# A change to a kernel

A Trainium2 kernel in Tile. Each change is traced through the code before it is run; then its result is given, and at the end why.

## The inputs

From the reference program:

~~~python
D_MODEL = 2048
BATCH = 1
SEQ = 256
DEPTH = 1
GRID_W = 64
MEM_LEN = 256
ATT_HEAD_DIM = 128
ATT_WIDTH = D_MODEL // 2
ATT_HEADS = ATT_WIDTH // ATT_HEAD_DIM
ATT_KV_HEADS = 2
Q_BLOCK = 128
ROPE_THETA = 10000.0
ML_WIDTH = D_MODEL - ATT_WIDTH
ML_HEADS = 4
ML_V_DIM = ML_WIDTH // ML_HEADS
ML_QK_DIM = ML_V_DIM // 2
ML_CHUNK = 64
MIX_WIDTH = ATT_WIDTH + ML_WIDTH
IN_SPLITS = (ATT_WIDTH, ATT_KV_HEADS * ATT_HEAD_DIM, ATT_KV_HEADS * ATT_HEAD_DIM,
             ML_HEADS * ML_QK_DIM, ML_HEADS * ML_QK_DIM, ML_WIDTH, ML_WIDTH,
             2 * ML_HEADS, 2 * ML_HEADS)
IN_TOTAL = sum(IN_SPLITS)
XA_HEADS = 4
XA_HEAD_DIM = D_MODEL // XA_HEADS
PEER_HEADS = 8
PEER_NKEYS = 128
PEER_EXPERTS = PEER_NKEYS * PEER_NKEYS
PEER_TOPK = 16
PEER_QDIM = 256
PEER_BLOCK = 128
ALPHA = (2.0 * DEPTH) ** 0.25
BETA = (8.0 * DEPTH) ** -0.25
LN_EPS = 1e-5
RMS_EPS = 1e-6
kernel_name = "hybrid_attn_mlstm_peer_encoder"
_first_inputs = setup_inputs
~~~

The reference program's inputs, by name, type and shape:

~~~text
x: float32 [1, 256, 2048]
mem: float32 [1, 256, 2048]
w_in: float32 [1, 2048, 4624]
b_igate: float32 [1, 2, 4]
b_fgate: float32 [1, 2, 4]
att_q_norm: float32 [1, 128]
att_k_norm: float32 [1, 128]
ml_norm: float32 [1, 1024]
w_out: float32 [1, 2048, 2048]
ln1_g: float32 [1, 2048]
ln1_b: float32 [1, 2048]
xa_wq: float32 [1, 2048, 2048]
xa_wk: float32 [1, 2048, 2048]
xa_wv: float32 [1, 2048, 2048]
xa_wo: float32 [1, 2048, 2048]
ln2_g: float32 [1, 2048]
ln2_b: float32 [1, 2048]
peer_wq: float32 [1, 2048, 2048]
peer_subkeys: float32 [1, 8, 2, 128, 128]
peer_u: float32 [1, 16384, 2048]
peer_v: float32 [1, 16384, 2048]
ln3_g: float32 [1, 2048]
ln3_b: float32 [1, 2048]
~~~

## The kernel

This version passes the check below.

~~~python
import math
from collections import deque
from contextlib import ExitStack
import concourse.bass as bass
import concourse.tile as tile
from concourse import mybir
from concourse.masks import make_identity
F32 = mybir.dt.float32
F32R = mybir.dt.float32r
U32 = mybir.dt.uint32
AF = mybir.ActivationFunctionType
ALU = mybir.AluOpType
AX = mybir.AxisListType
P = 128
T = 256
NT = 2
D = 2048
KT = D // P
ALPHA = 2.0 ** 0.25
LN_EPS = 1e-5
RMS_EPS = 1e-6
NEG = -1.0e30
HEADS = 8
NQ = 32
LEAD = 12
def body(tc, x, xT, memT, w_inA, w_inB, b_igate, b_fgate, att_q_norm, att_k_norm, ml_norm, w_out,
         ln1_g, ln1_b, xa_wq, xa_wk, xa_wv, xa_wo, ln2_g, ln2_b, lncol,
         peer_wq, subkeysT, peer_uT, peer_v, ln3_g, ln3_b, cos_t, sin_t, out,
         dbg=None, nq=NQ):
    nc = tc.nc
    V, S, G, PE = nc.vector, nc.scalar, nc.gpsimd, nc.tensor
    dbg = dbg or {}
    def dump(name, ap):
        if name in dbg:
            nc.sync.dma_start(dbg[name], ap)
    ctx = ExitStack()
    def pool(name, bufs=1, space=None, stack=ctx):
        kw = {"space": space} if space is not None else {}
        return stack.enter_context(tc.tile_pool(name=name, bufs=bufs, **kw))
    PS = bass.MemoryType.PSUM
    cp = pool("const")
    opB_p = pool("opB")
    acc_p = pool("acc")
    raw_p = pool("raw", 5)
    hi_p = pool("hi", 3)
    lo_p = pool("lo", 3)
    ps_tp = pool("ps_tp", 2, PS)
    ps_ms = pool("ps_ms", 2, PS)
    ps_pj = pool("ps_pj", 4, PS)
    dram = pool("dram", 1, bass.MemoryType.DRAM)
    def tp_tile(name):
        return ps_tp.tile([P, 512], F32, name=name, tag="tp")
    def ms_tile(name):
        return ps_ms.tile([P, 512], F32, name=name, tag="ms")
    def pj_tile(name):
        return ps_pj.tile([P, 512], F32, name=name, tag="pj")
    def raw_tile(name):
        return raw_p.tile([P, 2048], F32, name=name, tag="raw")
    ident = cp.tile([P, P], F32, name="ident")
    make_identity(nc, ident)
    iota = cp.tile([P, P], F32, name="iota")
    G.iota(iota, [[1, P]], channel_multiplier=0, allow_small_or_imprecise_dtypes=True)
    eps_c = cp.tile([P, 2], F32, name="eps_c")
    G.memset(eps_c[:, 0:1], RMS_EPS)
    G.memset(eps_c[:, 1:2], LN_EPS)
    def copy_on(eng, dst, src):
        if eng == 0:
            S.copy(dst, src)
        else:
            V.tensor_copy(dst, src)
    def split(hi, lo, src):
        S.copy(hi, src)
        V.tensor_tensor(lo, src, hi.bitcast(F32), ALU.subtract)
    def rsqrt(dst, src, scale, eps_ap, tmp_pool, n, nm):
        v = tmp_pool.tile([P, n], F32, name=f"rsv_{nm}", tag=f"rsv{n}")
        t = tmp_pool.tile([P, n], F32, name=f"rst_{nm}", tag=f"rst{n}")
        V.tensor_scalar(v, src, scale, eps_ap, ALU.mult, ALU.add)
        S.activation(t, v, AF.Ln)
        S.activation(dst, t, AF.Exp, scale=-0.5)
        V.tensor_tensor(t, dst, dst, ALU.mult)
        V.tensor_tensor(t, t, v, ALU.mult)
        V.tensor_scalar(t, t, -0.5, 1.5, ALU.mult, ALU.add)
        V.tensor_tensor(dst, dst, t, ALU.mult)
    def new_op(p, nm):
        return (p.tile([P, KT, T], F32R, name=nm + "_h", tag="oph"),
                p.tile([P, KT, T], F32R, name=nm + "_l", tag="opl"))
    def op_chunk(op, src, kg, nm):
        xs = raw_tile(f"{nm}s{kg}")[:, :1024].rearrange("p (k t) -> p k t", k=4)
        nc.sync.dma_start(xs, src[kg])
        hv, lv = op[0][:, kg * 4:kg * 4 + 4, :], op[1][:, kg * 4:kg * 4 + 4, :]
        split(hv, lv, xs)
    def proj_gen(op, w, width, nm, consumer, ps_tile=None, before=None):
        ps = [(ps_tile or pj_tile)(f"{nm}_ps{t}") for t in range(NT)]
        for kg in range(4):
            if before is not None:
                before(kg)
            raw = raw_tile(f"{nm}_r{kg}").rearrange("p (k c) -> p k c", k=4)[:, :, :width]
            nc.sync.dma_start(raw, w[kg])
            for k2 in range(2):
                hi = hi_p.tile([P, 1024], F32R, name=f"{nm}_h{kg}{k2}", tag="hi")
                lo = lo_p.tile([P, 1024], F32R, name=f"{nm}_l{kg}{k2}", tag="lo")
                hv = hi.rearrange("p (k c) -> p k c", k=2)[:, :, :width]
                lv = lo.rearrange("p (k c) -> p k c", k=2)[:, :, :width]
                split(hv, lv, raw[:, 2 * k2:2 * k2 + 2, :])
                for kk in range(2):
                    k = kg * 4 + k2 * 2 + kk
                    st, sp = k == 0, k == KT - 1
                    for t in range(NT):
                        s = slice(t * P, (t + 1) * P)
                        PE.matmul(ps[t][:, :width], op[0][:, k, s], hv[:, kk, :], start=st, stop=False)
                        PE.matmul(ps[t][:, :width], op[1][:, k, s], hv[:, kk, :], start=False, stop=False)
                    for t in range(NT):
                        s = slice(t * P, (t + 1) * P)
                        PE.matmul(ps[t][:, :width], op[0][:, k, s], lv[:, kk, :], start=False, stop=sp)
            if kg == 3:
                consumer(ps)
            yield
    side = deque()
    def step(n):
        while n > 0 and side:
            if next(side[0], "end") == "end":
                side.popleft()
            else:
                n -= 1
    def proj(*a, n=0, **k):
        for _ in proj_gen(*a, **k):
            step(n)
    lnc = cp.tile([P, 4, KT], F32, name="lnc")
    nc.scalar.dma_start(lnc, lncol)
    st1 = ExitStack()
    opA_p = pool("opA", 1, None, st1)
    st2 = ExitStack()
    ap_ = pool("attn", 1, None, st2)
    ap2 = pool("attn2", 2, None, st2)
    xop = new_op(opA_p, "xT")
    csr = raw_tile("csr")
    cs = csr[:, :512].rearrange("p (a n c) -> p a n c", a=2, n=NT)
    grow = csr[:, 512:768].rearrange("p (a c) -> p a c", a=2)
    nc.scalar.dma_start(cs[:, 0], cos_t.rearrange("(n p) c -> p n c", p=P))
    nc.scalar.dma_start(cs[:, 1], sin_t.rearrange("(n p) c -> p n c", p=P))
    nc.scalar.dma_start(grow[:, 0, :], att_q_norm.to_broadcast([P, P]))
    nc.scalar.dma_start(grow[:, 1, :], att_k_norm.to_broadcast([P, P]))
    bgate = ap_.tile([P, 16], F32, name="bgate")
    nc.scalar.dma_start(bgate[:, 0:8], b_igate.rearrange("o a b -> o (a b)").to_broadcast([P, 8]))
    nc.scalar.dma_start(bgate[:, 8:16], b_fgate.rearrange("o a b -> o (a b)").to_broadcast([P, 8]))
    tabc = ap_.tile([P, 2, NT, P], F32, name="tabc")
    tabs = ap_.tile([P, 2, NT, P], F32, name="tabs")
    for w_ in range(2):
        V.tensor_tensor(tabc[:, w_], cs[:, 0], grow[:, w_].unsqueeze(1).to_broadcast([P, NT, P]), ALU.mult)
        for hf in range(2):
            dst = tabs[:, w_].rearrange("p n (g h f) -> p n g h f", g=2, h=2)
            sn = cs[:, 1].rearrange("p n (g h f) -> p n g h f", g=2, h=2)
            gr = grow[:, w_].rearrange("p (g h f) -> p g h f", g=2, h=2)
            for n in range(NT):
                V.tensor_tensor(dst[:, n, :, hf, :], sn[:, n, :, hf, :], gr[:, :, 1 - hf, :], ALU.mult)
    mixop = new_op(opB_p, "mixT")
    hA = acc_p.tile([P, NT, D], F32, name="hA", tag="acc")
    hm = hA[:, :, 0:1024]
    mk = ap_.tile([P, NT, 512], F32, name="mk")
    mva = ap_.tile([P, NT, 4, 257], F32, name="mva")
    so = ap_.tile([P, NT, 1024], F32, name="so")
    gt = ap_.tile([P, NT, 16], F32, name="gt")
    G.memset(mva[:, :, :, 256:257], 1.0)
    def to_hA(c0):
        def f(ps):
            for t in range(NT):
                copy_on(t, hA[:, t, c0:c0 + 512], ps[t])
        return f
    def softmax_rows(sp, p, nblk, scale, nm):
        mx = ap2x.tile([P, nblk], F32, name=f"mx{nm}", tag=f"mx{nblk}")
        ls = ap2x.tile([P, nblk], F32, name=f"ls{nm}", tag=f"ls{nblk}")
        V.tensor_reduce(mx, sp, AX.X, ALU.max)
        V.tensor_scalar(mx, mx, -scale, None, ALU.mult)
        for j in range(nblk):
            S.activation(p[:, j, :], sp[:, j, :], AF.Exp, bias=mx[:, j:j + 1], scale=scale,
                         accum_out=ls[:, j:j + 1])
        V.reciprocal(ls, ls)
        for j in range(nblk):
            V.tensor_scalar(p[:, j, :], p[:, j, :], ls[:, j:j + 1], None, ALU.mult)
    ap2x = ap2
    def rope():
        ss = ap_.tile([P, NT, 10], F32, name="ss")
        for tt in range(NT):
            for h in range(10):
                scr = ap2.tile([P, 256], F32, name=f"sq{tt}{h}", tag="sq")
                S.activation(scr[:, :P], hA[:, tt, h * P:(h + 1) * P], AF.Square,
                             accum_out=ss[:, tt, h:h + 1])
            yield
        rs = ap_.tile([P, NT, 10], F32, name="rs")
        rsqrt(rs.rearrange("p a b -> p (a b)"), ss.rearrange("p a b -> p (a b)"),
              1.0 / P, eps_c[:, 0:1], ap_, 20, "qk")
        for tt in range(NT):
            for h0, nh, w_ in ((8, 2, 1), (0, 4, 0), (4, 4, 0)):
                qv = hA[:, tt, h0 * P:(h0 + nh) * P].rearrange("p (h f) -> p h f", h=nh)
                V.tensor_tensor(qv, qv, rs[:, tt, h0:h0 + nh].unsqueeze(2).to_broadcast([P, nh, P]), ALU.mult)
                t1 = ap2.tile([P, 4, P], F32, name=f"rt1_{tt}{h0}", tag="rt1", bufs=1)[:, :nh]
                t2 = ap2.tile([P, 4, P], F32, name=f"rt2_{tt}{h0}", tag="rt2")[:, :nh]
                q6 = qv.rearrange("p h (g a f) -> p h g a f", g=2, a=2)
                t6 = t2.rearrange("p h (g a f) -> p h g a f", g=2, a=2)
                s6 = tabs[:, w_, tt].rearrange("p (g a f) -> p g a f", g=2, a=2)
                for g_ in range(2):
                    for hf in range(2):
                        G.tensor_tensor(t6[:, :, g_, hf, :], q6[:, :, g_, 1 - hf, :],
                                        s6[:, g_, hf, :].unsqueeze(1).to_broadcast([P, nh, 32]), ALU.mult)
                V.tensor_tensor(t1, qv, tabc[:, w_, tt].unsqueeze(1).to_broadcast([P, nh, P]), ALU.mult)
                V.tensor_tensor(qv, t1, t2, ALU.add)
                yield
    def gqa():
        kT = ap_.tile([P, 2, T], F32, name="kT")
        def heads_T(dst, h0, nm):
            tp = tp_tile(nm)
            for j in range(2):
                for tt in range(NT):
                    PE.transpose(tp[:, j * T + tt * P:j * T + (tt + 1) * P],
                                 hA[:, tt, (h0 + j) * P:(h0 + j + 1) * P], ident)
            V.tensor_copy(dst.rearrange("p a b -> p (a b)"), tp)
        heads_T(kT, 8, "kTtp")
        yield
        scale = P ** -0.5
        for hp in range(4):
            kv = hp // 2
            qT = ap2.tile([P, 2, T], F32, name=f"qT{hp}", tag="qT")
            heads_T(qT, hp * 2, f"qTtp{hp}")
            yield
            pts = []
            for tt in range(NT):
                sp = ms_tile(f"gsp{hp}{tt}")
                for j in range(2):
                    PE.matmul(sp[:, j * T:(j + 1) * T], qT[:, j, tt * P:(tt + 1) * P], kT[:, kv, :],
                              start=True, stop=True)
                p = ap2.tile([P, 2, T], F32, name=f"gp{hp}{tt}", tag=f"gp{tt}", bufs=1)
                softmax_rows(sp.rearrange("p (a b) -> p a b", a=2), p, 2, scale, f"g{hp}{tt}")
                pts.append(p)
                yield
            o = ms_tile(f"go{hp}")
            for j in range(2):
                tp = tp_tile(f"gpt{hp}{j}")
                for sc in range(2):
                    for tt in range(NT):
                        PE.transpose(tp[:, sc * T + tt * P:sc * T + (tt + 1) * P],
                                     pts[tt][:, j, sc * P:(sc + 1) * P], ident)
                pT = ap2.tile([P, 2, T], F32, name=f"gpT{hp}{j}", tag="pT")
                copy_on(j, pT.rearrange("p a b -> p (a b)"), tp)
                for sc in range(2):
                    PE.matmul(o[:, j * T:(j + 1) * T], hA[:, sc, 1280 + kv * P:1280 + (kv + 1) * P],
                              pT[:, sc, :], start=sc == 0, stop=sc == 1)
                yield
            split(mixop[0][:, hp * 2:hp * 2 + 2, :], mixop[1][:, hp * 2:hp * 2 + 2, :],
                     o.rearrange("p (a b) -> p a b", a=2))
    ml = {}
    def mgates():
        V.tensor_tensor(gt, gt, bgate.unsqueeze(1).to_broadcast([P, NT, 16]), ALU.add)
        az = ap_.tile([P, NT, 8], F32, name="az")
        zf = gt[:, :, 8:16]
        S.activation(az, zf, AF.Abs)
        S.activation(az, az, AF.Exp, scale=-1.0)
        S.activation(az, az, AF.Ln, bias=1.0)
        V.scalar_tensor_tensor(zf, zf, 0.0, az, ALU.min, ALU.subtract)
        rows = raw_tile("gate_rows")
        li, lf, b = (rows[:4, i * 512:(i + 1) * 512].rearrange("p (a b) -> p a b", a=2) for i in range(3))
        zz = rows[:4, 1536:1536 + T]
        for dst, c0 in ((li, 0), (lf, 8)):
            tp = tp_tile(f"gtp{c0}")
            for d in range(2):
                for tt in range(NT):
                    PE.transpose(tp[:4, d * T + tt * P:d * T + (tt + 1) * P],
                                 gt[:, tt, c0 + 4 * d:c0 + 4 * d + 4], ident)
            V.tensor_copy(dst.rearrange("p a b -> p (a b)"), tp[:4, :])
        nM = ap_.tile([4, 2, T], F32, name="nM")
        eg = lf
        G.memset(zz, 0.0)
        yield
        def dr(a, d):
            return a[:, d, :] if d == 0 else a[:, d, ::-1]
        for d in range(2):
            V.tensor_tensor_scan(dr(b, d), dr(lf, d), zz, 0.0, ALU.add, ALU.add)
        V.tensor_tensor(li, li, b, ALU.subtract)
        for d in range(2):
            V.tensor_tensor_scan(dr(nM, d), dr(li, d), dr(li, d), 0.0, ALU.max, ALU.max)
        V.tensor_tensor(eg, b, nM, ALU.add)
        S.activation(eg.rearrange("p a b -> p (a b)"), eg.rearrange("p a b -> p (a b)"), AF.Exp, scale=-1.0)
        V.tensor_scalar(nM, nM, -1.0, None, ALU.mult)
        yield
        col = ap_.tile([P, 2, 2, NT, 4], F32, name="gcol")
        tp = tp_tile("gcoltp")
        for q, src in ((0, li), (1, eg)):
            for d in range(2):
                for tt in range(NT):
                    o = ((q * 2 + d) * NT + tt) * 4
                    PE.transpose(tp[:, o:o + 4], src[:, d, tt * P:(tt + 1) * P], ident[:4, :4])
        V.tensor_copy(col.rearrange("p a b c d -> p (a b c d)"), tp[:, :32])
        sel = ap_.tile([4, 4, P], F32, name="sel")
        V.tensor_copy(sel, ident[:4, :4].unsqueeze(2).to_broadcast([4, 4, P]))
        msk = ap_.tile([P, 2, P], F32, name="msk")
        G.memset(msk, 0.0)
        G.affine_select(msk[:, 0, :], msk[:, 0, :], pattern=[[1, P]], compare_op=ALU.is_ge, fill=NEG,
                        base=0, channel_multiplier=-1)
        G.affine_select(msk[:, 1, :], msk[:, 1, :], pattern=[[-1, P]], compare_op=ALU.is_ge, fill=NEG,
                        base=0, channel_multiplier=1)
        ml.update(nM=nM, col=col, sel=sel, msk=msk)
        mss = ap_.tile([P, NT, 4], F32, name="mss")
        ml.update(hm=hm, mss=mss)
        yield
    def mlstm(h):
        nM, col, sel, msk, hm, mss = (ml[k] for k in ("nM", "col", "sel", "msk", "hm", "mss"))
        qkT = ap2.tile([P, 2, T], F32, name=f"mqkT{h}", tag="mqkT")
        tp = tp_tile(f"mqkp{h}")
        for tt in range(NT):
            PE.transpose(tp[:, tt * P:(tt + 1) * P], hA[:, tt, 1536 + h * P:1536 + (h + 1) * P], ident)
            PE.transpose(tp[:, T + tt * P:T + (tt + 1) * P], mk[:, tt, h * P:(h + 1) * P], ident)
        S.copy(qkT.rearrange("p a b -> p (a b)"), tp)
        sT = ms_tile(f"msT{h}")
        for st in range(2):
            PE.matmul(sT[:, st * T:(st + 1) * T], qkT[:, 1, st * P:(st + 1) * P], qkT[:, 0, :],
                      start=True, stop=True)
        sS = ap2.tile([P, 2, T], F32, name=f"msS{h}", tag="msS", bufs=1)
        S.activation(sS.rearrange("p a b -> p (a b)"), sT, AF.Copy, scale=P ** -0.5)
        yield
        W = []
        for d in range(2):
            bc = tp_tile(f"mbc{h}{d}")
            PE.matmul(bc[:, :T], sel[:, h, :], nM[:, d, :], start=True, stop=True)
            dd = ap2.tile([P, 3, P], F32, name=f"mD{h}{d}", tag="mD")
            V.tensor_tensor(dd[:, 0:2, :], bc[:, :T].rearrange("p (a b) -> p a b", a=2),
                            msk[:, d, :].unsqueeze(1).to_broadcast([P, 2, P]), ALU.add)
            for st in range(2):
                S.activation(dd[:, st, :], dd[:, st, :], AF.Exp, bias=col[:, 0, d, st, h:h + 1])
            so_, to_ = (0, 1) if d == 0 else (1, 0)
            S.activation(dd[:, 2, :], bc[:, to_ * P:(to_ + 1) * P], AF.Exp, bias=col[:, 0, d, so_, h:h + 1])
            for st in range(2):
                V.tensor_tensor(dd[:, st, :], sS[:, st, st * P:(st + 1) * P], dd[:, st, :], ALU.mult)
            V.tensor_tensor(dd[:, 2, :], sS[:, so_, to_ * P:(to_ + 1) * P], dd[:, 2, :], ALU.mult)
            W.append(dd)
            yield
        for tt in range(NT):
            ps = []
            for d in range(2):
                o = ms_tile(f"mo{h}{tt}{d}")
                off = (d == 0 and tt == 1) or (d == 1 and tt == 0)
                PE.matmul(o[:, :257], W[d][:, tt, :], mva[:, tt, h, :], start=True, stop=not off)
                if off:
                    PE.matmul(o[:, :257], W[d][:, 2, :], mva[:, 1 - tt, h, :], start=False, stop=True)
                r = ap2.tile([P, 1], F32, name=f"mr{h}{tt}{d}", tag=f"mr{d}")
                V.tensor_tensor(r, o[:, 256:257], col[:, 1, d, tt, h:h + 1], ALU.max)
                V.scalar_tensor_tensor(r, o[:, 256:257], -1.0, r, ALU.mult, ALU.max)
                V.reciprocal(r, r)
                hv = hm[:, tt, h * 256:(h + 1) * 256]
                if d == 0:
                    S.activation(hv, o[:, :256], AF.Copy, scale=r)
                else:
                    V.scalar_tensor_tensor(hv, o[:, :256], r, hv, ALU.mult, ALU.add)
            scr = ap2.tile([P, 256], F32, name=f"msq{h}{tt}", tag="sq")
            S.activation(scr, hv, AF.Square, accum_out=mss[:, tt, h:h + 1])
            yield
    def mlstm_out():
        hm, mss = ml["hm"], ml["mss"]
        rs = ap_.tile([P, NT, 4], F32, name="mrs")
        rsqrt(rs.rearrange("p a b -> p (a b)"), mss.rearrange("p a b -> p (a b)"),
              1.0 / 256, eps_c[:, 0:1], ap_, 8, "ml")
        for tt in range(NT):
            for h in range(4):
                c = slice(h * 256, (h + 1) * 256)
                V.scalar_tensor_tensor(hm[:, tt, c], hm[:, tt, c], rs[:, tt, h:h + 1], so[:, tt, c],
                                       ALU.mult, ALU.mult)
        for kp in range(4):
            tp = tp_tile(f"mltp{kp}")
            for j in range(2):
                for tt in range(NT):
                    k = kp * 2 + j
                    PE.transpose(tp[:, j * T + tt * P:j * T + (tt + 1) * P], hm[:, tt, k * P:(k + 1) * P], ident)
            sl = slice(8 + kp * 2, 10 + kp * 2)
            split(mixop[0][:, sl, :], mixop[1][:, sl, :], tp.rearrange("p (a b) -> p a b", a=2))
    mlrow = raw_tile("mlrow")
    def sig(dst, src):
        S.activation(dst, src, AF.Exp, scale=-1.0)
    def sig2(c):
        for tt in range(NT):
            V.tensor_scalar(so[:, tt, c], so[:, tt, c], 1.0, None, ALU.add)
            V.reciprocal(so[:, tt, c], so[:, tt, c])
            G.tensor_tensor(so[:, tt, c], so[:, tt, c], mlrow[:, c], ALU.mult)
    def c_mk(ps):
        for t in range(NT):
            copy_on(t, mk[:, t, :], ps[t])
    def c_mv(h0):
        def f(ps):
            for t in range(NT):
                copy_on(t, mva[:, t, h0:h0 + 2, 0:256], ps[t].rearrange("p (a b) -> p a b", a=2))
        return f
    def c_g(ps):
        for t in range(NT):
            V.tensor_copy(gt[:, t, :], ps[t][:, 248:264])
        side.append(mgates())
        for t in range(NT):
            sig(so[:, t, 776:1024], ps[t][:, 0:248])
        sig2(slice(776, 1024))
    def c_mo(c0, w):
        def f(ps):
            for t in range(NT):
                sig(so[:, t, c0:c0 + w], ps[t][:, :w])
            sig2(slice(c0, c0 + w))
        return f
    def xchunk(kg):
        op_chunk(xop, xT, kg, "x")
        if kg == 3:
            nc.scalar.dma_start(mlrow[:, :1024], ml_norm.to_broadcast([P, 1024]))
    proj(xop, w_inB[1], 264, "pg", c_g, before=xchunk)
    proj(xop, w_inA[2], 512, "p2", to_hA(1024), n=1)
    proj(xop, w_inA[0], 512, "p0", to_hA(0), n=1)
    proj(xop, w_inA[1], 512, "p1", to_hA(512), n=1)
    side.append(rope())
    side.append(gqa())
    proj(xop, w_inA[3], 512, "p3", to_hA(1536), n=2)
    proj(xop, w_inA[4], 512, "p4", c_mk, n=2)
    proj(xop, w_inA[5], 512, "p5", c_mv(0), n=2)
    side.append(mlstm(0))
    side.append(mlstm(1))
    proj(xop, w_inA[6], 512, "p6", c_mv(2), n=3)
    side.append(mlstm(2))
    side.append(mlstm(3))
    proj(xop, w_inA[7], 512, "p7", c_mo(0, 512), n=4)
    proj(xop, w_inB[0], 264, "p8", c_mo(512, 264), n=4)
    step(1000)
    mlstm_out()
    dump("att_h", mixop[0].bitcast(F32))
    dump("att_l", mixop[1].bitcast(F32))
    st2.close()
    st2 = ExitStack()
    cr_ = pool("cross", 1, None, st2)
    cr2 = pool("cross2", 2, None, st2)
    ap2x = cr2
    res = acc_p.tile([P, NT, D], F32, name="res1", tag="acc")
    for tt in range(NT):
        nc.sync.dma_start(res[:, tt, :], x[0, tt * P:(tt + 1) * P, :])
    def add_res(bn, blk):
        def f(ps):
            c = slice(blk * 512, (blk + 1) * 512)
            for t in range(NT):
                V.scalar_tensor_tensor(res[:, t, c], res[:, t, c], ALPHA, ps[t], ALU.mult, ALU.add)
                V.bn_stats(bn[:, t, blk, :], res[:, t, c])
        return f
    def ln_stats(bn, nm, pl):
        mv = pl.tile([P, NT, 2], F32, name=f"mv{nm}", tag="lnmv")
        rs = pl.tile([P, NT], F32, name=f"lrs{nm}", tag="lnrs")
        nb = pl.tile([P, NT], F32, name=f"lnb{nm}", tag="lnnb")
        for t in range(NT):
            V.bn_aggr(mv[:, t, :], bn[:, t])
        rsqrt(rs, mv[:, :, 1], 1.0, eps_c[:, 1:2], pl, NT, f"ln{nm}")
        V.scalar_tensor_tensor(nb, mv[:, :, 0], -1.0, rs, ALU.mult, ALU.mult)
        return rs, nb, mv
    def ln_to_op(op, bn, li_, nm, pl, pl2):
        rs, nb, mv = ln_stats(bn, nm, pl)
        for blk in range(4):
            c = slice(blk * 512, (blk + 1) * 512)
            S.activation(res[:, 0, c], res[:, 0, c], AF.Identity, bias=nb[:, 0:1], scale=rs[:, 0:1])
            V.tensor_scalar(res[:, 1, c], res[:, 1, c], rs[:, 1:2], nb[:, 1:2], ALU.mult, ALU.add)
            for kp in range(2):
                tp = tp_tile(f"{nm}tp{blk}{kp}")
                tm = pl2.tile([P, 2, T], F32, name=f"{nm}tm{blk}{kp}", tag="lntm")
                k0 = blk * 4 + kp * 2
                for j in range(2):
                    for tt in range(NT):
                        PE.transpose(tp[:, j * T + tt * P:j * T + (tt + 1) * P],
                                     res[:, tt, (k0 + j) * P:(k0 + j + 1) * P], ident)
                for j in range(2):
                    V.tensor_scalar(tm[:, j, :], tp[:, j * T:(j + 1) * T],
                                    lnc[:, 2 * li_, k0 + j:k0 + j + 1], lnc[:, 2 * li_ + 1, k0 + j:k0 + j + 1],
                                    ALU.mult, ALU.add)
                hv, lv = op[0][:, k0:k0 + 2, :], op[1][:, k0:k0 + 2, :]
                S.copy(hv, tm)
                V.tensor_tensor(lv, tm, hv.bitcast(F32), ALU.subtract)
    def ln_res(g_row, b_row, nm):
        gr = raw_tile(f"{nm}g")
        br = raw_tile(f"{nm}b")
        nc.sync.dma_start(gr, g_row.to_broadcast([P, D]))
        nc.sync.dma_start(br, b_row.to_broadcast([P, D]))
        for t in range(NT):
            G.tensor_tensor(res[:, t, :], res[:, t, :], gr, ALU.mult)
            G.tensor_tensor(res[:, t, :], res[:, t, :], br, ALU.add)
    bn1 = cr_.tile([P, NT, 4, 6], F32, name="bn1")
    for blk in range(4):
        proj(mixop, w_out[blk], 512, f"wo{blk}", add_res(bn1, blk))
    x1op = new_op(opB_p, "x1T")
    ln_to_op(x1op, bn1, 0, "l1", cr_, cr2)
    mop = new_op(opA_p, "memT")
    for kg in range(4):
        op_chunk(mop, memT, kg, "m")
    ckT = cr_.tile([P, KT, T], F32, name="ckT")
    cv = cr_.tile([P, NT, D], F32, name="cv")
    def block_T(dst, ps, nm):
        kb = cr2.tile([P, NT, 512], F32, name=f"kb{nm}", tag="kb")
        for t in range(NT):
            copy_on(t, kb[:, t, :], ps[t])
        for kp in range(2):
            tp = tp_tile(f"{nm}btp{kp}")
            for j in range(2):
                for tt in range(NT):
                    PE.transpose(tp[:, j * T + tt * P:j * T + (tt + 1) * P],
                                 kb[:, tt, (kp * 2 + j) * P:(kp * 2 + j + 1) * P], ident)
            copy_on(kp, dst[:, kp * 2:kp * 2 + 2, :], tp.rearrange("p (a b) -> p a b", a=2))
    for blk in range(4):
        proj(mop, xa_wk[blk], 512, f"wk{blk}",
             lambda ps, blk=blk: block_T(ckT[:, blk * 4:blk * 4 + 4, :], ps, f"k{blk}"))
    def c_v(blk):
        def f(ps):
            for t in range(NT):
                copy_on(t, cv[:, t, blk * 512:(blk + 1) * 512], ps[t])
        return f
    for blk in range(4):
        proj(mop, xa_wv[blk], 512, f"wv{blk}", c_v(blk))
    ln_res(ln1_g, ln1_b, "l1r")
    oop = new_op(opA_p, "oT")
    def cross_head(h):
        def f(ps):
            qT = cr2.tile([P, 4, T], F32, name=f"cqT{h}", tag="cqT")
            block_T(qT, ps, f"q{h}")
            sp = ms_tile(f"csp{h}")
            for tt in range(NT):
                for k in range(4):
                    PE.matmul(sp[:, tt * T:(tt + 1) * T], qT[:, k, tt * P:(tt + 1) * P], ckT[:, h * 4 + k, :],
                              start=k == 0, stop=k == 3)
            p = cr2.tile([P, 2, T], F32, name=f"cp{h}", tag="cp")
            softmax_rows(sp.rearrange("p (a b) -> p a b", a=2), p, 2, 512 ** -0.5, f"c{h}")
            tp = tp_tile(f"cpt{h}")
            for sc in range(2):
                for tt in range(NT):
                    PE.transpose(tp[:, sc * T + tt * P:sc * T + (tt + 1) * P],
                                 p[:, tt, sc * P:(sc + 1) * P], ident)
            pT = cr2.tile([P, 2, T], F32, name=f"cpT{h}", tag="cpT")
            S.copy(pT.rearrange("p a b -> p (a b)"), tp)
            for kp in range(2):
                o = ms_tile(f"co{h}{kp}")
                for j in range(2):
                    c0 = h * 512 + (kp * 2 + j) * P
                    for sc in range(2):
                        PE.matmul(o[:, j * T:(j + 1) * T], cv[:, sc, c0:c0 + P], pT[:, sc, :],
                                  start=sc == 0, stop=sc == 1)
                sl = slice(h * 4 + kp * 2, h * 4 + kp * 2 + 2)
                split(oop[0][:, sl, :], oop[1][:, sl, :], o.rearrange("p (a b) -> p a b", a=2))
        return f
    for h in range(4):
        proj(x1op, xa_wq[h], 512, f"wq{h}", cross_head(h))
    bn2 = cr_.tile([P, NT, 4, 6], F32, name="bn2")
    for blk in range(4):
        proj(oop, xa_wo[blk], 512, f"wx{blk}", add_res(bn2, blk))
    x2op = new_op(opB_p, "x2T")
    ln_to_op(x2op, bn2, 1, "l2", cr_, cr2)
    dump("x2_h", x2op[0].bitcast(F32))
    dump("x2_l", x2op[1].bitcast(F32))
    st2.close()
    st1.close()
    stU = ExitStack()
    ghp = pool("gh", min(LEAD, nq), None, stU)
    sm_ = pool("small", 1, None, stU)
    gd = dram.tile([P, 16, P, 16], F32, name="gate_dram")
    stA = ExitStack()
    ta = pool("topA", 1, None, stA)
    ta2 = pool("topA2", 2, None, stA)
    toh = pool("toh", 6, None, stA)
    skT = ta.tile([P, 16, P], F32, name="skT")
    nc.sync.dma_start(skT, subkeysT)
    slT = ta.tile([P, 3, T], F32, name="slT")
    tvs = [ta.tile([P, 16, 16], F32, name=f"tv{t}") for t in range(NT)]
    tis = [ta.tile([P, 16, 16], U32, name=f"ti{t}") for t in range(NT)]
    def top16(vals, idx, src, scratch):
        V.max(vals[:, 0:8], src)
        V.max_index(idx[:, 0:8], vals[:, 0:8], src)
        V.match_replace(scratch, vals[:, 0:8], src, -3.0e38)
        V.max(vals[:, 8:16], scratch)
        V.max_index(idx[:, 8:16], vals[:, 8:16], scratch)
    def topk1(blk, tt, sS):
        for j in range(4):
            scr = ta2.tile([P, P], F32, name=f"scr{blk}{tt}{j}", tag="scr")
            top16(tvs[tt][:, blk * 4 + j, :], tis[tt][:, blk * 4 + j, :], sS[:, j, :], scr)
            if j % 2:
                yield
    def c_pq(blk):
        def f(ps):
            qbT = raw_tile(f"pqb{blk}")
            qb = qbT[:, :1024].rearrange("p (n c) -> p n c", n=NT)
            for t in range(NT):
                copy_on(t, qb[:, t, :], ps[t])
            qT = qbT[:, 1024:].rearrange("p (k t) -> p k t", k=4)
            for kp in range(2):
                tp = tp_tile(f"pqtp{blk}{kp}")
                for j in range(2):
                    for tt in range(NT):
                        PE.transpose(tp[:, j * T + tt * P:j * T + (tt + 1) * P],
                                     qb[:, tt, (kp * 2 + j) * P:(kp * 2 + j + 1) * P], ident)
                copy_on(0, qT[:, kp * 2:kp * 2 + 2, :], tp.rearrange("p (a b) -> p a b", a=2))
            for tt in range(NT):
                sp = ms_tile(f"pss{blk}{tt}")
                for j in range(4):
                    PE.matmul(sp[:, j * P:(j + 1) * P], qT[:, j, tt * P:(tt + 1) * P], skT[:, blk * 4 + j, :],
                              start=True, stop=True)
                sS = ta2.tile([P, 4, P], F32, name=f"psS{blk}{tt}", tag="psS")
                S.copy(sS.rearrange("p a b -> p (a b)"), sp)
                side.append(topk1(blk, tt, sS))
        return f
    for blk in range(4):
        proj(x2op, peer_wq[blk], 512, f"pq{blk}", c_pq(blk), n=1)
    ln_res(ln2_g, ln2_b, "l2r")
    ghs = {}
    def Ugen(q):
        def done(h):
            g = ghp.tile([P, NT, 512], F32, name=f"gh{q}", tag="gh")
            for t in range(NT):
                S.activation(g[:, t, :], h[t], AF.Gelu)
            ghs[q] = g
        return proj_gen(x2op, peer_uT[q], 512, f"u{q}", done, ps_tile=pj_tile if q < LEAD else ms_tile)
    def topk2(tt):
        iF, jF, bS = (ta2.tile([P, HEADS, 16], F32, name=f"{n}{tt}", tag=n) for n in ("iF", "jF", "bS"))
        tf = ta2.tile([P, 16, 16], F32, name=f"tf{tt}", tag="tf")
        V.tensor_copy(tf, tis[tt])
        tvv = tvs[tt].rearrange("p (h c) a -> p h c a", c=2)
        tff = tf.rearrange("p (h c) a -> p h c a", c=2)
        for hp in range(4):
            cand = ta2.tile([P, 2, 16, 16], F32, name=f"cand{tt}{hp}", tag="cand")
            pos = ta2.tile([P, 2, 16], U32, name=f"pos{tt}{hp}", tag="pos")
            for j in range(2):
                h = hp * 2 + j
                V.tensor_tensor(cand[:, j], tvv[:, h, 0, :].unsqueeze(2).to_broadcast([P, 16, 16]),
                                tvv[:, h, 1, :].unsqueeze(1).to_broadcast([P, 16, 16]), ALU.add)
                scr = ta2.tile([P, 256], F32, name=f"scc{tt}{h}", tag="scc")
                top16(bS[:, h, :], pos[:, j, :], cand[:, j].rearrange("p a b -> p (a b)"), scr)
                yield
            ab = ta2.tile([P, 2, 2, 16], U32, name=f"ab{tt}{hp}", tag="ab")
            V.tensor_scalar(ab[:, 0], pos, 4, None, ALU.logical_shift_right)
            V.tensor_scalar(ab[:, 1], pos, 15, None, ALU.bitwise_and)
            abf = ta2.tile([P, 2, 2, 16], F32, name=f"abf{tt}{hp}", tag="abf")
            V.tensor_copy(abf, ab)
            for c, dst in ((0, iF), (1, jF)):
                eq = ta2.tile([P, 32, 16], F32, name=f"eq{tt}{hp}{c}", tag="eq")
                V.tensor_tensor(eq, abf[:, c].rearrange("p h k -> p (h k)").unsqueeze(2).to_broadcast([P, 32, 16]),
                                iota[:, :16].unsqueeze(1).to_broadcast([P, 32, 16]), ALU.is_equal)
                for j in range(2):
                    ev = eq[:, j * 16:(j + 1) * 16, :]
                    G.tensor_tensor(ev, ev, tff[:, hp * 2 + j, c, :].unsqueeze(1).to_broadcast([P, 16, 16]),
                                    ALU.mult)
                V.tensor_reduce(dst[:, hp * 2:hp * 2 + 2, :].rearrange("p h k -> p (h k)"), eq, AX.X, ALU.add)
            yield
        mxs = ta2.tile([P, HEADS], F32, name=f"mxs{tt}", tag="mxs")
        V.tensor_copy(mxs, bS[:, :, 0])
        V.tensor_tensor(bS, bS, mxs.unsqueeze(2).to_broadcast([P, HEADS, 16]), ALU.subtract)
        S.activation(bS, bS, AF.Exp)
        V.tensor_reduce(mxs, bS, AX.X, ALU.add)
        V.reciprocal(mxs, mxs)
        V.tensor_tensor(bS, bS, mxs.unsqueeze(2).to_broadcast([P, HEADS, 16]), ALU.mult)
        tp = tp_tile(f"sltp{tt}")
        for i, src in enumerate((iF, jF, bS)):
            PE.transpose(tp[:, i * P:(i + 1) * P], src.rearrange("p h k -> p (h k)"), ident)
        V.tensor_copy(slT[:, :, tt * P:(tt + 1) * P], tp[:, :3 * P].rearrange("p (a b) -> p a b", a=3))
        V.tensor_scalar(niT[:, tt * P:(tt + 1) * P], slT[:, 0, tt * P:(tt + 1) * P], -1.0, None, ALU.mult)
        yield
    niT = ta.tile([P, T], F32, name="niT")
    def gates(tt):
        for tch in range(tt * 8, tt * 8 + 8):
            stg = raw_tile(f"stg{tch}").rearrange("p (i t) -> p i t", i=P)
            for t4 in range(4):
                gp = ms_tile(f"gp{tch}_{t4}")
                for t1 in range(4):
                    t = tch * 16 + t4 * 4 + t1
                    ohj = toh.tile([P, P], F32, name=f"ohj{t}", tag="ohj")
                    ohi = toh.tile([P, P], F32, name=f"ohi{t}", tag="ohi")
                    V.tensor_scalar(ohj, iota, slT[:, 1, t:t + 1], slT[:, 2, t:t + 1], ALU.is_equal, ALU.mult)
                    if t1 % 2:
                        S.activation(ohi, iota, AF.Abs, bias=niT[:, t:t + 1])
                        S.activation(ohi, ohi, AF.Relu, bias=1.0, scale=-1.0)
                    else:
                        V.tensor_scalar(ohi, iota, slT[:, 0, t:t + 1], None, ALU.is_equal)
                    PE.matmul(gp[:, t1 * P:(t1 + 1) * P], ohj, ohi, start=True, stop=True)
                S.copy(stg[:, :, t4 * 4:(t4 + 1) * 4].rearrange("p i t -> p t i"),
                       gp.rearrange("p (t i) -> p t i", t=4))
                yield
            nc.sync.dma_start(gd[:, tch], stg)
    for tt in range(NT):
        side.append(topk2(tt))
        side.append(gates(tt))
    for q in range(min(LEAD, nq)):
        for _ in Ugen(q):
            step(2)
    step(1000)
    dump("slT", slT)
    stA.close()
    stV = ExitStack()
    gp_ = pool("gate", 2, None, stV)
    aop = pool("aop", 2, None, stV)
    atp = pool("at", 2, None, stV)
    Gt = {}
    am = {}
    def Agen(q):
        if q % 2 == 0:
            gg = gp_.tile([P, 16, 8, 16], F32, name=f"G{q}", tag="G")
            nc.sync.dma_start(gg, gd[:, :, q * 4:q * 4 + 8, :])
            Gt[0] = gg
        gg = Gt[0]
        ah = aop.tile([P, 4, T], F32R, name=f"ah{q}", tag="ah")
        al = aop.tile([P, 4, T], F32R, name=f"al{q}", tag="al")
        for b in range(2):
            tp = tp_tile(f"ta{q}_{b}")
            for a in range(2):
                for t in range(NT):
                    PE.transpose(tp[:, a * T + t * P:a * T + (t + 1) * P],
                                 ghs[q][:, t, (2 * b + a) * P:(2 * b + a + 1) * P], ident)
            at = atp.tile([P, 2, T], F32, name=f"at{q}_{b}", tag="at")
            i0 = (q % 2) * 4 + 2 * b
            for a in range(2):
                V.tensor_tensor(at[:, a, :].rearrange("p (c t) -> p c t", c=16),
                                tp[:, a * T:(a + 1) * T].rearrange("p (c t) -> p c t", c=16),
                                gg[:, :, i0 + a, :], ALU.mult)
            sl = slice(2 * b, 2 * b + 2)
            S.copy(ah[:, sl, :], at)
            V.tensor_tensor(al[:, sl, :], at, ah[:, sl, :].bitcast(F32), ALU.subtract)
        am[q] = (ah, al)
        ghs.pop(q)
    def Vhalf(q, half):
        free = q >= nq - LEAD and half == 1
        o = [[(ms_tile if free and t == 0 else pj_tile)(f"o{t}{c}_{q}{half}") for c in range(2)] for t in range(NT)]
        ah, al = am[q]
        for ip in range(2):
            v = raw_tile(f"v{q}_{half}_{ip}").rearrange("p (i d) -> p i d", i=2)
            nc.sync.dma_start(v, peer_v[q, half, ip])
            for ii in range(2):
                a = ip * 2 + ii
                vh = hi_p.tile([P, 1024], F32R, name=f"vh{q}{half}{a}", tag="hi")
                vl = lo_p.tile([P, 1024], F32R, name=f"vl{q}{half}{a}", tag="lo")
                S.copy(vh, v[:, ii, :])
                V.tensor_tensor(vl, v[:, ii, :], vh.bitcast(F32), ALU.subtract)
                st, sp = a == 0, a == 3
                for t in range(NT):
                    s = slice(t * P, (t + 1) * P)
                    for c in range(2):
                        dd = slice(c * 512, (c + 1) * 512)
                        PE.matmul(o[t][c], ah[:, a, s], vh[:, dd], start=st, stop=False)
                        PE.matmul(o[t][c], al[:, a, s], vh[:, dd], start=False, stop=False)
                for t in range(NT):
                    s = slice(t * P, (t + 1) * P)
                    for c in range(2):
                        dd = slice(c * 512, (c + 1) * 512)
                        PE.matmul(o[t][c], ah[:, a, s], vl[:, dd], start=False, stop=sp)
        for t in range(NT):
            for c in range(2):
                dd = slice(half * 1024 + c * 512, half * 1024 + (c + 1) * 512)
                if q == 0:
                    V.scalar_tensor_tensor(res[:, t, dd], res[:, t, dd], ALPHA, o[t][c], ALU.mult, ALU.add)
                else:
                    V.tensor_tensor(res[:, t, dd], res[:, t, dd], o[t][c], ALU.add)
                if q == nq - 1:
                    V.bn_stats(bn3[:, t, half * 2 + c, :], res[:, t, dd])
    bn3 = sm_.tile([P, NT, 4, 6], F32, name="bn3")
    for q in range(nq):
        ug = Ugen(q + LEAD) if q + LEAD < nq else iter(())
        Agen(q)
        for half in range(2):
            Vhalf(q, half)
            next(ug, None)
            next(ug, None)
    rs, nb, mv = ln_stats(bn3, "l3", sm_)
    gr = raw_tile("l3g")
    br = raw_tile("l3b")
    nc.sync.dma_start(gr, ln3_g.to_broadcast([P, D]))
    nc.sync.dma_start(br, ln3_b.to_broadcast([P, D]))
    for blk in range(4):
        c = slice(blk * 512, (blk + 1) * 512)
        for t in range(NT):
            S.activation(res[:, t, c], res[:, t, c], AF.Identity, bias=nb[:, t:t + 1], scale=rs[:, t:t + 1])
            V.tensor_tensor(res[:, t, c], res[:, t, c], gr[:, c], ALU.mult)
            (G if t else V).tensor_tensor(res[:, t, c], res[:, t, c], br[:, c], ALU.add)
            nc.sync.dma_start(out[0, t * P:(t + 1) * P, c], res[:, t, c])
    stV.close()
    stU.close()
    ctx.close()
_OUTS = [((1, 256, 2048), 'float32')]
def _rope_tables():
    import numpy as np
    t = np.arange(256)
    inv = (np.float32(10000.0) ** (-np.arange(32, dtype=np.float32) / np.float32(32))).astype(np.float32)
    ang_r = (t // 64).astype(np.float32)[:, None] * inv
    ang_c = (t % 64).astype(np.float32)[:, None] * inv
    cos = np.concatenate([np.cos(ang_r), np.cos(ang_r), np.cos(ang_c), np.cos(ang_c)], 1)
    sin = np.concatenate([-np.sin(ang_r), np.sin(ang_r), -np.sin(ang_c), np.sin(ang_c)], 1)
    return cos.astype(np.float32), sin.astype(np.float32)
def _layout(inputs):
    import numpy as np
    a = {k: np.asarray(v) for k, v in inputs.items()}
    def blocks(w, width):
        return w.reshape(4, 4, P, -1, width).transpose(3, 0, 2, 1, 4)
    def cols(m):
        return m[0].T.reshape(4, 4, P, T).transpose(0, 2, 1, 3)
    r = {"x": a["x"], "xT": cols(a["x"]), "memT": cols(a["mem"]),
         "w_inA": blocks(a["w_in"][0][:, :4096], 512), "w_inB": blocks(a["w_in"][0][:, 4096:], 264)}
    for n in ("b_igate", "b_fgate", "att_q_norm", "att_k_norm", "ml_norm"):
        r[n] = a[n]
    r["w_out"] = blocks(a["w_out"][0], 512)
    for n in ("ln1_g", "ln1_b"):
        r[n] = a[n]
    for n in ("xa_wq", "xa_wk", "xa_wv", "xa_wo"):
        r[n] = blocks(a[n][0], 512)
    for n in ("ln2_g", "ln2_b"):
        r[n] = a[n]
    r["lncol"] = np.stack([a[n].reshape(KT, P).T for n in ("ln1_g", "ln1_b", "ln2_g", "ln2_b")], 1)
    r["peer_wq"] = blocks(a["peer_wq"][0], 512)
    r["subkeysT"] = a["peer_subkeys"][0].reshape(16, P, P).transpose(2, 0, 1)
    r["peer_uT"] = a["peer_u"][0].reshape(NQ, 512, 4, 4, P).transpose(0, 2, 4, 3, 1)
    r["peer_v"] = a["peer_v"][0].reshape(NQ, 2, 2, P, 2, 1024).transpose(0, 4, 1, 3, 2, 5)
    for n in ("ln3_g", "ln3_b"):
        r[n] = a[n]
    r["cos"], r["sin"] = _rope_tables()
    return {n: np.ascontiguousarray(v) for n, v in r.items()}
def kernel(**inputs):
    import numpy as _np
    import concourse.bacc as _bacc
    import concourse.tile as _tile
    from concourse import mybir as _mybir
    from concourse.bass_utils import run_bass_kernel_spmd as _run
    nc = _bacc.Bacc("TRN2", target_bir_lowering=False, num_devices=1)
    arrays, args = {}, []
    for name, a in _layout(inputs).items():
        arrays[f"in_{name}_dram"] = a
        args.append(nc.dram_tensor(f"in_{name}_dram", a.shape, _mybir.dt.from_np(a.dtype), kind="ExternalInput").ap())
    for i, (shape, dtype) in enumerate(_OUTS):
        dt = _mybir.dt.from_np(_np.dtype(dtype))
        args.append(nc.dram_tensor(f"out_{i}_dram", shape, dt, kind="ExternalOutput").ap())
    with _tile.TileContext(nc) as tc:
        body(tc, *args)
    r = _run(nc, [arrays], core_ids=[0])
    got = tuple(r.results[0][f"out_{i}_dram"] for i in range(len(_OUTS)))
    return got[0]
~~~

## The check

Each version is built for the chip and then run in the instruction-level simulator with its race detector on. The run must end, and the outputs must be finite and agree with the reference within bounds. A version can fail by a data race, a semaphore race, a deadlock, NaN or inf, wrong values, a read of memory that it has not written, or a refusal by the build. The simulator fills memory that was never written with NaN and refuses most reads of bytes that still belong to an earlier tile. Tile gives a tile its slot at its first write; tiles of one tag take their slots in the order in which the code first writes them, while other ready work may be reordered; a deadlock over slots is found when the kernel is built.

## Change 1, to the kernel above

~~~diff
--- before.py
+++ after.py
@@ -22,7 +22,7 @@
 NEG = -1.0e30
 HEADS = 8
 NQ = 32
-LEAD = 12
+LEAD = 10
 def body(tc, x, xT, memT, w_inA, w_inB, b_igate, b_fgate, att_q_norm, att_k_norm, ml_norm, w_out,
          ln1_g, ln1_b, xa_wq, xa_wk, xa_wv, xa_wo, ln2_g, ln2_b, lncol,
          peer_wq, subkeysT, peer_uT, peer_v, ln3_g, ln3_b, cos_t, sin_t, out,
@@ -113,18 +113,25 @@
                         s = slice(t * P, (t + 1) * P)
                         PE.matmul(ps[t][:, :width], op[0][:, k, s], lv[:, kk, :], start=False, stop=sp)
             if kg == 3:
-                consumer(ps)
+                late.append(lambda: consumer(ps))
             yield
+    late = deque()
     side = deque()
-    def step(n):
-        while n > 0 and side:
-            if next(side[0], "end") == "end":
-                side.popleft()
+    def flush():
+        while late:
+            late.popleft()()
+    def step(n, q=side):
+        flush()
+        while n > 0 and q:
+            if next(q[0], "end") == "end":
+                q.popleft()
             else:
                 n -= 1
     def proj(*a, n=0, **k):
-        for _ in proj_gen(*a, **k):
-            step(n)
+        g = proj_gen(*a, **k)
+        for i, _ in enumerate(g):
+            if i < 3:
+                step(n)
     lnc = cp.tile([P, 4, KT], F32, name="lnc")
     nc.scalar.dma_start(lnc, lncol)
     st1 = ExitStack()
@@ -407,16 +414,13 @@
     proj(xop, w_inA[2], 512, "p2", to_hA(1024), n=1)
     proj(xop, w_inA[0], 512, "p0", to_hA(0), n=1)
     proj(xop, w_inA[1], 512, "p1", to_hA(512), n=1)
-    side.append(rope())
-    side.append(gqa())
-    proj(xop, w_inA[3], 512, "p3", to_hA(1536), n=2)
-    proj(xop, w_inA[4], 512, "p4", c_mk, n=2)
-    proj(xop, w_inA[5], 512, "p5", c_mv(0), n=2)
-    side.append(mlstm(0))
-    side.append(mlstm(1))
-    proj(xop, w_inA[6], 512, "p6", c_mv(2), n=3)
-    side.append(mlstm(2))
-    side.append(mlstm(3))
+    late.append(lambda: side.extend([rope(), gqa()]))
+    proj(xop, w_inA[3], 512, "p3", to_hA(1536), n=3)
+    proj(xop, w_inA[4], 512, "p4", c_mk, n=3)
+    proj(xop, w_inA[5], 512, "p5", c_mv(0), n=3)
+    late.append(lambda: side.extend([mlstm(0), mlstm(1)]))
+    proj(xop, w_inA[6], 512, "p6", c_mv(2), n=4)
+    late.append(lambda: side.extend([mlstm(2), mlstm(3)]))
     proj(xop, w_inA[7], 512, "p7", c_mo(0, 512), n=4)
     proj(xop, w_inB[0], 264, "p8", c_mo(512, 264), n=4)
     step(1000)
@@ -479,6 +483,7 @@
     bn1 = cr_.tile([P, NT, 4, 6], F32, name="bn1")
     for blk in range(4):
         proj(mixop, w_out[blk], 512, f"wo{blk}", add_res(bn1, blk))
+    flush()
     x1op = new_op(opB_p, "x1T")
     ln_to_op(x1op, bn1, 0, "l1", cr_, cr2)
     mop = new_op(opA_p, "memT")
@@ -507,6 +512,7 @@
         return f
     for blk in range(4):
         proj(mop, xa_wv[blk], 512, f"wv{blk}", c_v(blk))
+    flush()
     ln_res(ln1_g, ln1_b, "l1r")
     oop = new_op(opA_p, "oT")
     def cross_head(h):
@@ -539,9 +545,11 @@
         return f
     for h in range(4):
         proj(x1op, xa_wq[h], 512, f"wq{h}", cross_head(h))
+    flush()
     bn2 = cr_.tile([P, NT, 4, 6], F32, name="bn2")
     for blk in range(4):
         proj(oop, xa_wo[blk], 512, f"wx{blk}", add_res(bn2, blk))
+    flush()
     x2op = new_op(opB_p, "x2T")
     ln_to_op(x2op, bn2, 1, "l2", cr_, cr2)
     dump("x2_h", x2op[0].bitcast(F32))
@@ -555,7 +563,7 @@
     stA = ExitStack()
     ta = pool("topA", 1, None, stA)
     ta2 = pool("topA2", 2, None, stA)
-    toh = pool("toh", 6, None, stA)
+    toh = pool("toh", 16, None, stA)
     skT = ta.tile([P, 16, P], F32, name="skT")
     nc.sync.dma_start(skT, subkeysT)
     slT = ta.tile([P, 3, T], F32, name="slT")
@@ -653,10 +661,20 @@
         yield
     niT = ta.tile([P, T], F32, name="niT")
     def gates(tt):
+        pend = deque()
+        def finish():
+            tch, t4, stg, ohs = pend.popleft()
+            gp = ms_tile(f"gp{tch}_{t4}")
+            for t1, (ohj, ohi) in enumerate(ohs):
+                PE.matmul(gp[:, t1 * P:(t1 + 1) * P], ohj, ohi, start=True, stop=True)
+            S.copy(stg[:, :, t4 * 4:(t4 + 1) * 4].rearrange("p i t -> p t i"),
+                   gp.rearrange("p (t i) -> p t i", t=4))
+            if t4 == 3:
+                nc.sync.dma_start(gd[:, tch], stg)
         for tch in range(tt * 8, tt * 8 + 8):
             stg = raw_tile(f"stg{tch}").rearrange("p (i t) -> p i t", i=P)
             for t4 in range(4):
-                gp = ms_tile(f"gp{tch}_{t4}")
+                ohs = []
                 for t1 in range(4):
                     t = tch * 16 + t4 * 4 + t1
                     ohj = toh.tile([P, P], F32, name=f"ohj{t}", tag="ohj")
@@ -667,18 +685,29 @@
                         S.activation(ohi, ohi, AF.Relu, bias=1.0, scale=-1.0)
                     else:
                         V.tensor_scalar(ohi, iota, slT[:, 0, t:t + 1], None, ALU.is_equal)
-                    PE.matmul(gp[:, t1 * P:(t1 + 1) * P], ohj, ohi, start=True, stop=True)
-                S.copy(stg[:, :, t4 * 4:(t4 + 1) * 4].rearrange("p i t -> p t i"),
-                       gp.rearrange("p (t i) -> p t i", t=4))
+                    ohs.append((ohj, ohi))
+                pend.append((tch, t4, stg, ohs))
+                if len(pend) > 2:
+                    finish()
                 yield
-            nc.sync.dma_start(gd[:, tch], stg)
-    for tt in range(NT):
-        side.append(topk2(tt))
-        side.append(gates(tt))
+        while pend:
+            finish()
+    side2 = deque()
+    side.append(topk2(0))
+    late_gates = [0]
+    def lead_step(n, k):
+        step(n)
+        if not side and late_gates[0] < NT:
+            side2.append(gates(late_gates[0]))
+            late_gates[0] += 1
+            if late_gates[0] < NT:
+                side.append(topk2(late_gates[0]))
+        step(k, side2)
     for q in range(min(LEAD, nq)):
-        for _ in Ugen(q):
-            step(2)
-    step(1000)
+        for i, _ in enumerate(Ugen(q)):
+            lead_step(1, 2 if q < 7 else 3)
+    while side or side2:
+        lead_step(1, 2)
     dump("slT", slT)
     stA.close()
     stV = ExitStack()
@@ -749,23 +778,35 @@
     bn3 = sm_.tile([P, NT, 4, 6], F32, name="bn3")
     for q in range(nq):
         ug = Ugen(q + LEAD) if q + LEAD < nq else iter(())
-        Agen(q)
+        if q == 0:
+            Agen(q)
         for half in range(2):
+            if half == 1 and q + 1 < nq:
+                Agen(q + 1)
             Vhalf(q, half)
             next(ug, None)
             next(ug, None)
-    rs, nb, mv = ln_stats(bn3, "l3", sm_)
+        flush()
     gr = raw_tile("l3g")
     br = raw_tile("l3b")
     nc.sync.dma_start(gr, ln3_g.to_broadcast([P, D]))
     nc.sync.dma_start(br, ln3_b.to_broadcast([P, D]))
-    for blk in range(4):
-        c = slice(blk * 512, (blk + 1) * 512)
-        for t in range(NT):
-            S.activation(res[:, t, c], res[:, t, c], AF.Identity, bias=nb[:, t:t + 1], scale=rs[:, t:t + 1])
+    for t in range(NT):
+        mv = sm_.tile([P, 2], F32, name=f"mv3{t}")
+        rs = sm_.tile([P, 1], F32, name=f"rs3{t}")
+        nb = sm_.tile([P, 1], F32, name=f"nb3{t}")
+        V.bn_aggr(mv, bn3[:, t])
+        rsqrt(rs, mv[:, 1:2], 1.0, eps_c[:, 1:2], sm_, 1, f"l3{t}")
+        V.scalar_tensor_tensor(nb, mv[:, 0:1], -1.0, rs, ALU.mult, ALU.mult)
+        for blk in range(4):
+            c = slice(blk * 512, (blk + 1) * 512)
+            if blk % 2 == 0:
+                S.activation(res[:, t, c], res[:, t, c], AF.Identity, bias=nb, scale=rs)
+            else:
+                V.tensor_scalar(res[:, t, c], res[:, t, c], rs, nb, ALU.mult, ALU.add)
             V.tensor_tensor(res[:, t, c], res[:, t, c], gr[:, c], ALU.mult)
-            (G if t else V).tensor_tensor(res[:, t, c], res[:, t, c], br[:, c], ALU.add)
-            nc.sync.dma_start(out[0, t * P:(t + 1) * P, c], res[:, t, c])
+            (V if blk % 2 else G).tensor_tensor(res[:, t, c], res[:, t, c], br[:, c], ALU.add)
+            (nc.scalar if blk % 2 else nc.sync).dma_start(out[0, t * P:(t + 1) * P, c], res[:, t, c])
     stV.close()
     stU.close()
     ctx.close()
~~~

### Trace

1. Hunks in order.
 - `LEAD` 12→10: bufs of pool `gh`, and the `pj`/`ms` choice in `Ugen` and `Vhalf`.
 - `proj_gen`: the consumer is queued in `late` instead of being called.
 - `flush`, `step(n, q=side)`, `proj`: a step runs `late` first; `proj` steps only for i<3.
 - Projections p3..p8: the side generators are added through `late`.
 - New `flush()` calls after w_out, xa_wv, xa_wq and xa_wo.
 - `toh` bufs 6→16 (tags `ohj`, `ohi`).
 - `gates`: matmuls deferred through `pend` (PSUM tag `ms`, raw `stg`).
 - Lead loop: `side2`, `late_gates`, `lead_step`.
 - V loop: `Agen(q + 1)` is moved ahead, with `flush()` per q.
 - Tail: per-row-block layer norm, new tiles `mv3`, `rs3`, `nb3`, and output DMAs on two queues.

2. Deferred consumers in general. A projection ends at kg=3 with `late.append(lambda: consumer(ps))`, and i=3 does no step. The consumer therefore runs at the next projection's i=0, after that projection's kg=0 matmuls are traced. Tag `pj` has 4 slots: two hold the old sums and two the new ones. The old pair is released by the consumer, before any third pair is first written. No slot cycle arises.

3. Attention order: can rope run before p1's columns of `hA` exist? `late` holds p1's consumer, then the extension `side.extend([rope(), gqa()])`. The p3 step at i=0 drains them in that order, so columns 0..1279 are written before rope. mlstm(0) and mlstm(1) are queued behind p5's `c_mv(0)`, and mlstm(2) and mlstm(3) behind p6's `c_mv(2)`. mgates enters `side` when `c_g` is flushed at p2 i=0, ahead of everything. The last consumer, `c_mo(512, 264)`, is flushed by `step(1000)` before `mlstm_out` reads `so`. Order holds here.

4. Cross part. wo3 is closed by `flush()` before `ln_to_op` reads `res` and `bn1`. The wk3 consumer runs in wv0's first step, before any `cross_head` reads `ckT`. wv3 is closed by the flush before `ln_res`; wq3 by the flush before wx0 reads `oop`; wx3 by the flush before `x2op`. Each read has its flush.

5. PEER queries: which line flushes `c_pq(3)`? Run the loop `proj(x2op, peer_wq[blk], ..., c_pq(blk), n=1)`.
 - blk 0: its consumer is left in `late`.
 - blk 1, i=0: `c_pq(0)` runs and appends topk1(0,0) and topk1(0,1) to `side`.
 - blk 2, i=0: `c_pq(1)`. blk 3, i=0: `c_pq(2)`.
 - blk 3, i=3: `c_pq(3)` enters `late` and no step follows.

 The next lines are `ln_res(ln2_g, ln2_b, "l2r")`, definitions, and then `side.append(topk2(0))`. None of them calls `flush` or `step`. So topk2(0) is queued while `c_pq(3)` is still pending.

6. Queue contents at that point. Six topk1 generators with two yields each make 12 items. Steps in blk 1, 2 and 3 took 3 each, so 9. Three items remain, followed by topk2(0). The first `lead_step(1, 2)` calls `step(1)`, whose `flush()` runs `c_pq(3)`; that appends topk1(3,0) and topk1(3,1) behind topk2(0). The deque is served from `q[0]` until it ends, so topk2(0) runs in full before topk1(3,0).

7. What topk2(0) reads. Its first instructions include `V.tensor_copy(tf, tis[tt])`, over all [P,16,16] of `tis[0]`. The writer is `top16(tvs[tt][:, blk * 4 + j, :], tis[tt][:, blk * 4 + j, :], ...)`. Blocks 0..2 write rows 0..11; rows 12..15 come only from topk1(3,0), traced later. Later, at hp=3, `tvv[:, h, 0, :]` for h=6 and 7 reads rows 12..15 of `tvs[0]`, also unwritten. Could Tile reorder the later write ahead of the read? Dependencies follow the traced order, so the late write is a write after a read and must come after it. The tile has its slot from the first write in blk 0, so no slot refusal hides this. The 4×16 values per partition are either never written or left over from the attention and cross pools whose space has been released. The read is bad on every schedule.

8. In the old code the consumer ran inside the blk 3 projection, before either topk2 was appended. In the new code topk2(1) is appended by `lead_step` only once `side` is empty, hence after topk1(3,1); only tt=0 is affected.

9. SBUF sum in the top-k phase, since `toh` grows by 10240 and `gh` shrinks by 8192. const 1312, opB 32768, acc 16384, raw 40960, hi+lo 24576, gh 40960, small up to 448, topA 16384, topA2 2×10912 = 21824, toh 2×512×16 = 16384. Total 212000 bytes. The Trainium skill's SBUF page gives about 208 KiB usable; about 800 bytes remain, so a space refusal is not forecast, though the margin is thin.

10. `gates`: at most 2 pending groups plus the one being written are live, 12 of 16 slots per tag. `finish` writes one `ms` tile and copies it out at once, and at t4=3 stores `stg`, at most two groups late; raw has 5 slots. gates(0) is made only after `side` is empty, so `slT` and `niT` are already written. No cycle.

11. V loop: `Ugen(q + LEAD)` gets four `next` calls and its `done` is flushed at the end of q, after `Agen(q)` was traced at q-1; ten `gh` slots suffice. `ms` is used by Ugen up to q=21 and by free halves from q=22. In the tail, `bn3` is complete after q=31, and `rs`, `nb` are [P,1] scalars written before use. These places close.

12. Weighing: the certain fault is topk2(0) reading rows 12..15 of `tis[0]`, before anything writes them. It is met early in the lead loop, ahead of any output. The simulator should stop at that read as unwritten or stale bytes; NaN propagation or wrong values would be only secondary forms. The tight SBUF total is the only competing earlier stop.

Verdict before the run: it reads memory that it has not written, or goes out of bounds (chance of passing: 3 in 100).

### Result

The version read memory that it had not written, or went out of bounds.

~~~text
RuntimeError: Attempt to read data for sbuf tensor ti0_5623 (id: 828) accessed memory that's potentially conflicting with
  - cv_2966 (line 493, 
~~~

## Trying a fix

Steps 5 to 7 found this. The message's `ti0_5623` (id 828) is `tis[0]`, read by topk2(0) before rows 12 to 15 are written; `cv_2966`, line 493, is the closed cross pool's tile on those bytes. The message is cut after the line number.

~~~diff
--- before.py
+++ after.py
@@ -607,4 +607,5 @@
     for blk in range(4):
         proj(x2op, peer_wq[blk], 512, f"pq{blk}", c_pq(blk), n=1)
+    flush()
     ln_res(ln2_g, ln2_b, "l2r")
     ghs = {}
~~~

The flush runs `c_pq(3)` before `side.append(topk2(0))`, so topk1(3,0) and topk1(3,1) stand ahead of topk2(0) and all 16 rows of `tis[0]` and `tvs[0]` are written first. No space is added. Three topk1 items are still queued when `psS` takes new tiles, as in the version that built, so a slot cycle is unlikely. The remaining risk is a later fault in the gates, V loop or tail, which had not been reached. Chance of passing: 89 in 100.

The patched version passed the check.

The run confirms that order: the gates, V loop and tail, unreached before, pass too, though not on a chip. The patch cures the fault and follows the `flush()` pattern already used after `xa_wq` and `xa_wo`. It gives up the deferral of one consumer, `c_pq(3)`, past the first `Ugen` chunk. A `flush()` directly before `side.append(topk2(0))` would also serve; that place was not run.

## Why change 1 failed

The deciding rule is Tile's: it orders dependent accesses to a tile as they are traced, so a write traced after a read can only follow it. Before the change, `consumer(ps)` was called inside the projection, ahead of both topk2 appends.

A chip would be harmed (not run): by the code, heads 6 and 7 of the first 128 tokens would take leftover bytes as scores and indices.

The trace in hindsight. The forecast was right. Step 5 decided it, with the queue order of step 6 and the unwritten rows of step 7. Step 7 is inexact in one place: `tvv[:, h, 0, :]` for h=6 and 7 reads only rows 12 and 14 of `tvs[0]`, and rows 13 and 15 are read by `tvv[:, h, 1, :]` in the same instruction. The result settles step 7's either-or, since the bytes were leftover from the cross pool. It also bears out step 9's forecast of no space refusal, because the build went through. The trace named no second fault. The patched version keeps the same pools, deferred gates and V loop, and its pass agrees with steps 10 and 11.

To carry over. When a consumer is moved into a deferred queue, check that its writes, and those of any work that it queues in turn, are still traced before whatever reads them. Draining the queue before a reader is queued ensures this here, and so does letting the reader join the deferred queue behind the consumer.
